# A change to a kernel

A Trainium2 kernel in Tile. Each change is traced through the code before it is run; then its result is given, and at the end why.

## The inputs

From the reference program:

~~~python
D_MODEL = 1024
BATCH = 1
SEQ = 512
DEPTH = 1
DEC_BATCH = 8
DEC_SEQ = 4
PAST_LEN = 4096
PAGE_SIZE = 128
D_RNN = D_MODEL
N_LRU_BLOCKS = 8
LRU_BLOCK = D_RNN // N_LRU_BLOCKS
CONV_LRU = 4
LRU_C = 8.0
N_HEADS = 8
N_KV = 2
HEAD_DIM = D_MODEL // N_HEADS
WINDOW = 128
N_BUCKETS = 32
MAX_EXACT = N_BUCKETS // 2
MAX_DISTANCE = 128
D_FF = 4 * D_MODEL
CONV_FF = 3
EPS = 1e-6
Q_COLS = N_HEADS * HEAD_DIM
KV_COLS = N_KV * HEAD_DIM
IN_COLS = D_RNN + Q_COLS + 2 * KV_COLS + 2 * D_MODEL
kernel_name = "hawk_swa_sink_convffn_step"
_drawn_inputs = setup_inputs
def setup_inputs(seed: int = 0) -> dict:
    key = jax.random.key(seed)
    ks = jax.random.split(key, 32)
    nrm = lambda k, shape, s: s * jax.random.normal(k, shape, jnp.float32)
    u = jax.random.uniform(ks[20], (DEPTH, D_RNN), jnp.float32, 0.9, 0.999)
    sa = u ** (1.0 / LRU_C)
    return {
        "x_prompt": nrm(ks[0], (BATCH, SEQ, D_MODEL), 1.0),
        "x_sample": nrm(ks[1], (DEC_BATCH, DEC_SEQ, D_MODEL), 1.0),
        "state_lru_h": nrm(ks[2], (DEPTH, DEC_BATCH, D_RNN), 0.5),
        "state_lru_conv": nrm(ks[3], (DEPTH, DEC_BATCH, CONV_LRU - 1, D_RNN), 1.0),
        "cache_win_k": nrm(ks[4], (DEPTH, DEC_BATCH, WINDOW, N_KV, HEAD_DIM), 1.0),
        "cache_win_v": nrm(ks[5], (DEPTH, DEC_BATCH, WINDOW, N_KV, HEAD_DIM), 1.0),
        "state_ffn_conv": nrm(ks[6], (DEPTH, DEC_BATCH, CONV_FF - 1, 2 * D_FF), 1.0),
        "norm_mix_pre": 1.0 + nrm(ks[7], (DEPTH, D_MODEL), 0.05),
        "norm_mix_post": 1.0 + nrm(ks[8], (DEPTH, D_MODEL), 0.05),
        "norm_ffn_pre": 1.0 + nrm(ks[9], (DEPTH, D_MODEL), 0.05),
        "norm_ffn_post": 1.0 + nrm(ks[10], (DEPTH, D_MODEL), 0.05),
        "w_in": nrm(ks[11], (DEPTH, D_MODEL, IN_COLS), D_MODEL ** -0.5),
        "conv_lru_w": nrm(ks[12], (DEPTH, CONV_LRU, D_RNN), CONV_LRU ** -0.5),
        "conv_lru_b": nrm(ks[13], (DEPTH, D_RNN), 0.01),
        "lru_wr": nrm(ks[14], (DEPTH, N_LRU_BLOCKS, LRU_BLOCK, LRU_BLOCK), LRU_BLOCK ** -0.5),
        "lru_br": nrm(ks[15], (DEPTH, D_RNN), 0.1),
        "lru_wi": nrm(ks[16], (DEPTH, N_LRU_BLOCKS, LRU_BLOCK, LRU_BLOCK), LRU_BLOCK ** -0.5),
        "lru_bi": nrm(ks[17], (DEPTH, D_RNN), 0.1),
        "lru_lambda": jnp.log(sa) - jnp.log1p(-sa),
        "w_lru_o": nrm(ks[18], (DEPTH, D_RNN, D_MODEL), D_RNN ** -0.5),
        "w_attn_o": nrm(ks[19], (DEPTH, Q_COLS, D_MODEL), Q_COLS ** -0.5),
        "w_out": nrm(ks[21], (DEPTH, D_MODEL, D_MODEL), D_MODEL ** -0.5),
        "attn_sink": nrm(ks[22], (DEPTH, N_HEADS), 1.0),
        "rel_bias": nrm(ks[23], (N_BUCKETS, N_HEADS), 0.5),
        "w_up": nrm(ks[24], (DEPTH, D_MODEL, 2 * D_FF), D_MODEL ** -0.5),
        "ffn_conv_w": nrm(ks[25], (DEPTH, CONV_FF, 2 * D_FF), CONV_FF ** -0.5),
        "ffn_conv_b": nrm(ks[26], (DEPTH, 2 * D_FF), 0.01),
        "w_down": nrm(ks[27], (DEPTH, D_FF, D_MODEL), D_FF ** -0.5),
    }
def setup_inputs(seed=0):
    import zlib
    import numpy as np
    out = dict(_drawn_inputs(seed))
    spreads = {}
    factors = {'ffn_conv_b': 6.958}
    for name, (base, spread) in spreads.items():
        noise = np.random.default_rng([zlib.crc32(name.encode()), seed]).standard_normal(out[name].shape)
        drawn = base * np.exp(spread * noise) if base else spread * noise
        out[name] = __import__('jax').numpy.asarray(drawn.astype(out[name].dtype))
    for name, factor in factors.items():
        out[name] = (out[name] * factor).astype(out[name].dtype)
    return out
~~~

## The kernel

This version passes the check below. Parts that the changes do not touch are left out, as marked.

~~~python
import math
from contextlib import ExitStack
import numpy as np
import concourse.bass as bass
import concourse.tile as tile
from concourse import mybir
from concourse.masks import make_identity
from concourse._compat import with_exitstack
F32 = mybir.dt.float32
F32R = mybir.dt.float32r
AF = mybir.ActivationFunctionType
ALU = mybir.AluOpType
AX = mybir.AxisListType
P = 128
D = 1024
KD = D // P
SEQ = 512
DB = 8
DT = 4
NS = DB * DT
NT = SEQ + NS
HALF = ((0, 256), (256, NT))
HALF2 = ((0, 272), (272, NT))
HN = 272
BP = SEQ - HN
NH = 8
NKV = 2
HD = 128
WIN = 128
NBK = 32
# ... lines 31 to 33 left out
NEG = -1.0e30
EPS = 1e-6
SCALE = HD ** -0.5
SKEY = 2 * WIN + NKV * NS
# ... lines 38 to 59 left out
FB = (1.0,)
LASTS = 4
HELD = 5
TY = 1
TX = 4
DNS = 5
LAST_PLACES = {29: ('p3', 'p1', 'a22'), 30: ('p3', 'p1', 'a22'), 31: ('p1', 'a22')}
FIRST = 5
# ... lines 68 to 74 stand in the diff
def _bucket(d):
    n = np.maximum(d, 0)
    nf = np.maximum(n, 1).astype(np.float32)
    large = 16 + (np.log(nf / np.float32(16)) / np.float32(math.log(8.0)) * np.float32(16)).astype(np.int32)
    return np.where(n < 16, n, np.minimum(large, NBK - 1))
def _shape_constants():
    t = np.arange(WIN)
    ohp = np.zeros((NBK, WIN), np.float32)
    ohp[_bucket(WIN - 1 - t), t] = 1.0
    ohs = np.zeros((DT, NBK, SKEY), np.float32)
    msk = np.full((2, DB // 2, NH, DT, SKEY), NEG, np.float32)
    for tq in range(DT):
        for kv in range(NKV):
            hs = slice(4 * kv, 4 * kv + 4)
            for j in range(WIN):
                dd = tq + WIN - j
                if 0 <= dd < WIN:
                    ohs[tq, _bucket(np.array(dd)), kv * WIN + j] = 1.0
                    msk[:, :, hs, tq, kv * WIN + j] = 0.0
            for b in range(DB):
                for tk in range(DT):
                    dd = tq - tk
                    if 0 <= dd < WIN:
                        col = 2 * WIN + kv * NS + b * DT + tk
                        ohs[tq, _bucket(np.array(dd)), col] = 1.0
                        msk[b // 4, b % 4, hs, tq, col] = 0.0
    hsel = np.zeros((NH, DB // 2, NH, DT), np.float32)
    for h in range(NH):
        hsel[h, :, h, :] = 1.0
    return {
        "c_ohp": ohp,
        "c_ohs": ohs.reshape(DT * NBK, SKEY),
        "c_msk": msk.reshape(2, P, SKEY),
        "c_hsel": hsel.reshape(NH, P),
    }
@with_exitstack
def hawk_step(ctx, tc, I, O):
    nc = tc.nc
    act, dve, pool, pe = nc.scalar, nc.vector, nc.gpsimd, nc.tensor
    keep = ctx.enter_context(tc.tile_pool(name="const", bufs=1))
    sp = ctx.enter_context(tc.tile_pool(name="slots", bufs=S_BUFS))
    wp = ctx.enter_context(tc.tile_pool(name="wsplit", bufs=W_BUFS))
    tp = ctx.enter_context(tc.tile_pool(name="temps", bufs=T_BUFS))
    rp = ctx.enter_context(tc.tile_pool(name="raw", bufs=RAW_BUFS))
    smp = ctx.enter_context(tc.tile_pool(name="small", bufs=4))
    psm = ctx.enter_context(tc.tile_pool(name="psm", bufs=3, space=bass.MemoryType.PSUM))
    psx = ctx.enter_context(tc.tile_pool(name="psx", bufs=5, space=bass.MemoryType.PSUM))
# ... lines 122 to 124 left out
    cp = mixer.enter_context(tc.tile_pool(name="mixer_const", bufs=1))
    mixer.enter_context(tc.manual_schedule(engines={act.engine, dve.engine, pool.engine}))
    def S(name, dt=F32):
        return sp.tile([P, SLOT], dt, tag="s", name=name)
    def T(name, dt=F32):
        return tp.tile([P, FLAT + 4], dt, tag="t", name=name)
    def RAW(name):
        return rp.tile([P, D], F32, tag="raw", name=name)
    def PM(name):
        return psm.tile([P, 512], F32, tag="mm", name=name)
    def PX(name):
        return psx.tile([P, 512], F32, tag="aux", name=name)
    def SM(name, shape, tag="sm"):
        return smp.tile(shape, F32, tag=tag, name=name)
    def f32(ap):
        return ap.bitcast(F32)
    def mm(out, l, r, start, stop):
        pe.matmul(out, l, r, start=start, stop=stop)
    def sub(out, a, b):
        dve.tensor_tensor(out=out, in0=a, in1=b, op=ALU.subtract)
    def mul(out, a, b):
        dve.tensor_tensor(out=out, in0=a, in1=b, op=ALU.mult)
    def add(out, a, b):
# ... lines 148 to 154 stand in the diff
    def sides():
        for e in sorted((e for e in side if e[0] <= now[0]), key=lambda e: e[:2]):
            try:
                e[0] = now[0] + (next(e[2]) or 1)
            except StopIteration:
                side.remove(e)
    def tick(target=0, dt=1):
        now[0] += dt
# ... lines 163 to 171 stand in the diff
            f()
        last.clear()
# ... lines 174 to 183 stand in the diff
    def wsrc(key):
        kind = key[0]
        if kind in ("wr", "wi"):
            return I["lru_" + kind][0, 4 * key[1]:4 * key[1] + 4].rearrange("n c d -> c n d")
        w = {"in": w_in, "lo": I["w_lru_o"][0], "ao": I["w_attn_o"][0], "out": I["w_out"][0]}[kind]
        c = key[-1]
        return w[:, c * P:(c + 1) * P].rearrange("(k p) n -> p k n", p=P)
    qkv_order = (16, 18, 8, 9, 10, 11, 17, 19, 12, 13, 14, 15)
    order = [("in", c) for c in qkv_order]
    order += [("in", c) for c in range(8)]
    order += [("in", 28 + c) for c in range(5)] + [("wg", 0)] + [("in", 28 + c) for c in range(5, 8)]
    order += [("ao", c) for c in range(8)] + [("wg", 1)]
    order += [("in", 20 + c) for c in range(8)]
    order += [("lo", c) for c in range(8)]
    order += [("out", c) for c in range(8)]
    wpos = {k: i for i, k in enumerate(order)}
    in_slots = {("out", c) for c in range(3, 8)} | {("in", c) for c in qkv_order[3:FIRST]}
    wraw, wunits, wnext = {}, {}, [0]
    def wname(i):
        return "_".join(str(z) for z in order[i])
    def wload(i):
        key = order[i]
        raw = wraw[i] = rp.tile([P, KD, P], F32, tag="raw", name="raw_" + wname(i))
        if key[0] == "wg":
            for z, nme in enumerate(("lru_wr", "lru_wi")):
                nc.sync.dma_start(out=raw[:, 4 * z:4 * z + 4, :],
                                  in_=I[nme][0, 4 * key[1]:4 * key[1] + 4].rearrange("n c d -> c n d"))
        else:
            nc.sync.dma_start(out=raw, in_=wsrc(key))
    def wclaim(target):
        target = min(target, 2 * len(order))
        for i in range(len(wraw), min(len(order), (target + 1) // 2 + 2)):
            if target:
                wload(i)
# ... lines 218 to 224 stand in the diff
            if order[i] in in_slots:
                t_ = S(f"w{x}{u}_{wname(i)}", F32R)[:, 0:512]
                t_ = t_.rearrange("p (k n) -> p k n", k=4)
            else:
# ... lines 229 to 235 stand in the diff
        (eng or dve).tensor_tensor(out=hl[1], in0=raw, in1=f32(hl[0]), op=ALU.subtract)
    def upto(key, a, look):
        return 2 * (wpos[key] + look) + a + 1
    class Full:
        def __init__(self, name, half=HALF):
            self.name, self.half, self.t = name, half, {}
        def alloc(self, k):
            new = S if k or self.name not in APART else (lambda nm, dt: cp.tile([P, SLOT], dt, name=nm))
            self.t[k] = (new(f"{self.name}H{k}", F32R), new(f"{self.name}L{k}", F32R))
            return self.t[k]
        def get(self, k, a, j):
            lo, hi = self.half[a]
            return self.t[k][j][:, lo:hi]
    class Pairs:
        half = HALF2
        def __init__(self, name):
            self.name, self.t = name, {}
        def get(self, k, a, j):
# ... lines 254 to 259 stand in the diff
            wh, wl = (wunits[2 * wpos[key] + k // 4][j][:, k % 4, :] for j in range(2))
            xh, xl = X.get(k, a, 0), X.get(k, a, 1)
            mm(ps[:, :n], wh, xh, k == 0, False)
            mm(ps[:, :n], wh, xl, False, False)
            mm(ps[:, :n], wl, xh, False, k == KD - 1)
    def step(key, X, a, done, target=None, look=2, quick=False):
        first_ = key == order[0] and a == 0
        ps = first_ps if first_ else PM("pm" + "_".join(str(z) for z in key) + f"_{a}")
        if first_:
            pass
        elif quick:
            mmhalf(ps, key, X, a, range(4))
            now[0] += 0.5
# ... lines 273 to 282 stand in the diff
    TOK = [(i * P, P, xp[i * P:(i + 1) * P, :]) for i in range(4)] + [(SEQ, NS, xs)]
    rows_a = cp.tile([32, P], F32, name="rows_a")
    act.dma_start(out=rows_a[0:8, :], in_=I["norm_mix_pre"].rearrange("o (k p) -> (o k) p", p=P))
    warm = keep.tile([P, 1], F32, name="warm")
    act.activation(warm, epst, AF.Sqrt)
    xt = {}
    def xload(i, halves=(0, 1)):
        t0, n, src = TOK[i]
        for z in halves:
            xt[i, z] = S(f"x{i}_{z}")
            nc.sync.dma_start(out=xt[i, z][:n, 0:512], in_=src[:, 512 * z:512 * z + 512])
    raw0 = wraw[0] = rp.tile([P, KD, P], F32, tag="raw", name="raw_" + wname(0))
    for z in range(2):
        xload(0, (z,))
# ... lines 297 to 310 stand in the diff
        nc.sync.dma_start(out=rows_a[r:r + 8, :], in_=I[nme].rearrange("o (k p) -> (o k) p", p=P))
    pv = keep.tile([P, 96], F32, name="pv")
# ... lines 313 to 319 stand in the diff
    for z in range(KEEP):
        dummy(z)
    G_PRE, G_POST, G_FPRE, G_FPOST, C_W, C_B, C_BR, C_BI, C_LAM = 0, 8, 16, 24, 32, 64, 72, 80, 88
    def newton_rstd(r, v, s_, sq):
        act.activation(s_, sq, AF.Sqrt, scale=1.0 / D, bias=epst)
        dve.tensor_scalar(v, sq, 1.0 / D, EPS, ALU.mult, ALU.add)
        dve.reciprocal(r, s_)
        mul(s_, r, r)
        stt(s_, s_, -0.5, v, ALU.mult, ALU.mult)
        stt(r, s_, 1.5, r, ALU.add, ALU.mult)
    h = Full("h")
    for k in range(KD):
        h.alloc(k)
    ss = cp.tile([P, 4, 5], F32, name="ss")
    dve.memset(ss, 1.0)
    def xsquare(i, z, on_act):
        n = TOK[i][1]
        j_, x_, o_ = T(f"jk{i}_{z}")[:n, 0:512], xt[i, z][:n, 0:512], ss[:n, z, i:i + 1]
        if on_act:
            act.activation(j_, x_, AF.Square, accum_out=o_)
        else:
            dve.scalar_tensor_tensor(out=j_, in0=x_, scalar=1.0, in1=x_, op0=ALU.mult, op1=ALU.mult, accum_out=o_)
    def xsquares(i):
        xsquare(i, 0, True)
        xsquare(i, 1, False)
# ... lines 345 to 351 left out
    def hsplit(k, a, ps):
        g = pv[:, G_PRE + k:G_PRE + k + 1]
        act.activation(h.get(k, a, 0), ps, AF.Copy, scale=g)
        stt(h.get(k, a, 1), ps, g, f32(h.get(k, a, 0)), ALU.mult, ALU.subtract)
    xsquare(0, 0, True)
    xsquare(1, 0, False)
    act.copy(pv[:, 0:8], ps0[:, 0:8])
    u0, u1 = wclaim(2)
    first_ps = PM("pm_first")
    def first_mm(k, i0, i1, start=False, stop=False):
        mm(first_ps[:, :256], wunits[k // 4][i0][:, k % 4, :], h.get(k, 0, i1), start, stop)
    ps_ta = []
    def turn_a(z):
        for kk in (2 * z, 2 * z + 1):
# ... lines 366 to 388 stand in the diff
    def keep_a(k):
        act.copy(xn[k][:, 0:256], ps_ta[k // 2][:, k % 2 * 256:k % 2 * 256 + 256])
    def keep_b(k, ps):
        (dve.tensor_copy if k % 4 > 1 else act.copy)(xn[k][:, 256:NT], ps[:, :288])
    def put_away():
# ... lines 394 to 400 stand in the diff
            ps = PX(f"ps_tb{k}")
            for i in (2, 3, 4):
                t0, n, _ = TOK[i]
                pe.transpose(ps[:, t0 - 256:t0 - 256 + n], xtile(i, k), ident[:n, :n])
            tb.append(ps)
            last.append(lambda k=k, ps=ps: hsplit(k, 1, ps[:, :288]))
        last.extend(lambda k=k, ps=tb[k]: keep_b(k, ps) for k in ks)
    def roots(i0, i1):
        dg = T(f"dg_{i0}")
        t0 = TOK[i0][0]
        spans = [(TOK[i][0] - t0, TOK[i][1], i) for i in range(i0, i1)]
        n = spans[-1][0] + spans[-1][1]
        last.append(lambda: xrstd(i0, i1))
        for o, w, i in spans:
# ... lines 415 to 425 stand in the diff
        last.extend(lambda k=k: keep_a(k) for k in range(6))
        yield
        turn_b(range(4))
        last.extend(lambda k=k: keep_a(k) for k in (6, 7))
        yield
        turn_b(range(4, KD))
        last.extend(lambda i=i: xsquares(i) for i in (3, 4))
        yield
        yield from roots(2, 5)
        dve.tensor_scalar(rq, ss[:, 1, 0:4], SCALE, None, ALU.mult)
    rows_b = cp.tile([64, P], F32, name="rows_b")
    nc.sync.dma_start(out=rows_b[0:32, :], in_=I["conv_lru_w"].rearrange("o t (k p) -> (o t k) p", p=P))
    for r, nme in ((32, "conv_lru_b"), (40, "lru_br"), (48, "lru_bi"), (56, "lru_lambda")):
        nc.sync.dma_start(out=rows_b[r:r + 8, :], in_=I[nme].rearrange("o (k p) -> (o k) p", p=P))
    fv = keep.tile([P, 256], F32, name="fv")
    rows_f = cp.tile([P, 2, P], F32, name="rows_f")
    fw = I["ffn_conv_w"].rearrange("o t (k p) -> (o t k) p", p=P)
    nc.sync.dma_start(out=rows_f[:, 0, :], in_=fw[0:128, :])
    nc.sync.dma_start(out=rows_f[0:64, 1, :], in_=fw[128:192, :])
    nc.sync.dma_start(out=rows_f[64:128, 1, :], in_=I["ffn_conv_b"].rearrange("o (k p) -> (o k) p", p=P))
    cc = cp.tile([P, 8], F32, name="cc")
    cneg = cp.tile([P, 8], F32, name="cneg")
    la = cp.tile([P, 8], F32, name="la")
    lz = cp.tile([P, 8], F32, name="lz")
    lz2 = cp.tile([P, 8], F32, name="lz2")
    st_rows = [S(f"st_rows{z}") for z in range(2)]
    for z, t_ in enumerate(st_rows):
        zs = slice(512 * z, 512 * z + 512)
        nc.sync.dma_start(out=t_[0:24, 0:512], in_=I["state_lru_conv"][0, :, :, zs].rearrange("b i d -> (b i) d"))
        nc.sync.dma_start(out=t_[24:32, 0:512], in_=I["state_lru_h"][0, :, zs])
    stT = cp.tile([P, KD, 32], F32, name="stT")
    def params():
        ps = PX("ps_rows")
        pe.transpose(ps[:, 0:32], rows_a[:, :], ident[:32, :32])
        pe.transpose(ps[:, 32:96], rows_b[:, :], ident[:64, :64])
        pe.transpose(ps[:, 128:256], rows_f[:, 0, :], ident)
        pe.transpose(ps[:, 256:384], rows_f[:, 1, :], ident)
        px = PX("ps_st")
        for k in range(KD):
            pe.transpose(px[:, k * 32:(k + 1) * 32], st_rows[k // 4][:32, (k % 4) * P:(k % 4 + 1) * P], ident[:32, :32])
# ... lines 466 to 468 left out
        dve.tensor_copy(stT, px[:, 0:256].rearrange("p (k r) -> p k r", k=KD))
# ... lines 470 to 472 left out
        act.activation(la, la, AF.Exp, scale=-1.0)
# ... lines 474 to 476 left out
        pmul = lambda o, x, y: pool.tensor_tensor(out=o, in0=x, in1=y, op=ALU.mult)
        pmul(lz, lz, la)
        pmul(lz2, lz, lz)
        pool.tensor_scalar(cc, lz2, 1.0 / 17.0, 1.0 / 15.0, ALU.mult, ALU.add)
# ... lines 481 to 484 left out
        pool.tensor_scalar(la, lam, -1.0, 0.0, ALU.mult, ALU.max)
        pool.tensor_scalar(cc, cc, 2.0, None, ALU.mult)
        pool.tensor_tensor(out=cc, in0=cc, in1=la, op=ALU.add)
        pool.tensor_scalar(cneg, cc, -8.0, None, ALU.mult)
        pool.tensor_scalar(cc, cc, 8.0, None, ALU.mult)
        yield
    sinkb = cp.tile([P, NH], F32, name="sinkb")
    nc.sync.dma_start(out=sinkb, in_=I["attn_sink"].partition_broadcast(P))
    sink8 = cp.tile([NH, 1], F32, name="sink8")
    nc.sync.dma_start(out=sink8, in_=I["attn_sink"].rearrange("o h -> h o"))
    hsel = cp.tile([NH, P], F32, name="hsel")
    nc.sync.dma_start(out=hsel, in_=I["c_hsel"])
    sinkr = cp.tile([P, 1], F32, name="sinkr")
    lt = cp.tile([P, DB // 2, NH, DT], F32, name="lt")
    pool.memset(lt, 0.0)
    rel4 = cp.tile([P, NH], F32, name="rel4")
    for t in range(DT):
        nc.sync.dma_start(out=rel4[32 * t:32 * t + 32, :], in_=I["rel_bias"])
    biasS = cp.tile([P, 2, SKEY], F32, name="biasS")
# ... lines 504 to 517 stand in the diff
            for b in range(DB // 2):
                pool.tensor_copy(lt[32 * t:32 * t + 32, b, :, t], rel4[32 * t:32 * t + 32, :])
        ohs = T("ohs")[:, 0:SKEY]
        nc.sync.dma_start(out=ohs, in_=I["c_ohs"])
        mk = []
        for g in range(2):
            m_ = T(f"mk{g}")[:, 0:SKEY]
            nc.sync.dma_start(out=m_, in_=I["c_msk"][g])
            mk.append(m_)
        yield 2
        ps = PX("ps_bs")
        mm(ps[:, 0:SKEY], lt.rearrange("p b h t -> p (b h t)"), ohs, True, True)
        mm(ps[:, 384:385], hsel, sink8, True, True)
# ... lines 531 to 535 left out
    def load_rep(hp):
        r = rscr[2 * hp:2 * hp + 2, :]
        pool.dma_start(out=rrep[hp], in_=bass.AP(r.tensor, r.offset, [[3 * WIN, 2], [0, P], [1, 3 * WIN]]))
    def load_btab(hp):
        bt = S(f"btab{hp}")[:, 0:512].rearrange("p (h j) -> p h j", h=2)
        src = rrep[hp][:, :, :]
        a = bass.AP(src.tensor, src.offset + WIN - 1, [[3 * WIN - 1, P], [3 * WIN * P, 2], [1, 2 * WIN]])
        pool.dma_start(out=bt, in_=a)
        btab[hp] = bt
    def cache_shift():
        for src, dst in (("cache_win_k", "s_win_k"), ("cache_win_v", "s_win_v")):
            act.dma_start(out=O[dst][0, :, 0:WIN - DT, :, :].rearrange("b j k d -> b (j k d)"),
                           in_=I[src][0, :, DT:WIN, :, :].rearrange("b j k d -> b (j k d)"))
        yield
    qs = cp.tile([P, DB, NH, DT], F32, name="qs")
    kn = cp.tile([P, NKV, NS], F32, name="kn")
    vn = cp.tile([P, NKV, NS], F32, name="vn")
    Q, K, V, A = Full("q"), Full("k"), Full("v"), Full("a")
    def split_ps(X, k, a, ps, extra=()):
        n = HALF[a][1] - HALF[a][0]
        act.activation(X.get(k, a, 0), ps[:, :n], AF.Copy)
        for dst, src in extra:
            act.copy(dst, src)
        sub(X.get(k, a, 1), ps[:, :n], f32(X.get(k, a, 0)))
    def scaled(dst, ps, a):
        lo, hi = HALF[a]
        mul(dst, ps[:, :hi - lo], rep[:, lo:hi])
# ... lines 563 to 568 left out
    def k_out(kv, kt):
        px = PX(f"pk{kv}")
        pe.transpose(px[:, 0:P], kt, ident)
# ... lines 572 to 576 left out
    def k_done(kv, a, ps):
        t = T(f"ks{kv}_{a}")
        scaled(t[:, 0:HALF[a][1] - HALF[a][0]], ps, a)
        if a == 0:
            K.alloc(kv)
            last.append(lambda: split_ps(K, kv, a, t))
        else:
            kt = SM(f"klast{kv}", [P, P])
            last.append(lambda: split_ps(K, kv, a, t, [(kn[:, kv, :], t[:, 256:288]), (kt, t[:, 128:256])]))
            start_at(now[0] + 2, k_out(kv, kt))
    vtmp = {}
    def v_tok(kv, v):
        px = PX(f"pv{kv}")
        for n in range(4):
            pe.transpose(px[:, n * P:(n + 1) * P], v[:, n * P:(n + 1) * P], ident)
        yield
        vh, vl = V.alloc(kv)
        act.activation(vh[:, 0:512], px, AF.Copy)
# ... lines 595 to 599 left out
    def v_done(kv, a, ps):
        lo, hi = HALF[a]
        if a == 0:
            vtmp[kv] = T(f"v{kv}")
        v = vtmp[kv]
        scaled(v[:, lo:hi], ps, a)
        if a == 1:
            act.copy(vn[:, kv, :], v[:, SEQ:NT])
            start_at(now[0] + 1, v_tok(kv, v))
    def softmax_a(s3, nh, sink, nm):
        st = SM("st_" + nm, [P, 6, 2], "st")
        mx, ng, sm, dn, ex = (st[:, z, :nh] for z in range(5))
        dve.tensor_reduce(mx, s3, AX.X, ALU.max)
        dve.tensor_tensor(out=mx, in0=mx, in1=sink, op=ALU.max)
        dve.tensor_scalar(ng, mx, -1.0, None, ALU.mult)
        sub(dn, sink, mx)
        for j in range(nh):
            act.activation(s3[:, j, :], s3[:, j, :], AF.Exp, bias=ng[:, j:j + 1], accum_out=sm[:, j:j + 1])
        act.activation(ex, dn, AF.Exp)
        return sm, ex
    def softmax_b(s3, nh, sm, ex):
# ... lines 621 to 627 stand in the diff
            mul(qs[:, :, hd, :], qs[:, :, hd, :], r)
        yield
    pvps = {}
    def attn_unit(hp, n):
        kv, np_ = hp // 2, n // 2
        nk = 1 if n == 0 else 2
        w = nk * P
        k0 = (n + 1) * P - w
        kh, kl = (K.t[kv][j][:, k0:k0 + w] for j in range(2))
        ps = PX(f"psc{hp}_{n}")
        for j in range(2):
            qh, ql = (Q.t[2 * hp + j][z][:, n * P:(n + 1) * P] for z in range(2))
            o = ps[:, j * w:(j + 1) * w]
            mm(o, qh, kh, True, False)
            mm(o, ql, kh, False, False)
            mm(o, qh, kl, False, True)
        yield
        s = T(f"s{hp}_{n}")
        s3 = s[:, 0:2 * w].rearrange("p (h j) -> p h j", h=2)
        stt(s3, ps[:, 0:2 * w].rearrange("p (h j) -> p h j", h=2), rq[:, n:n + 1], btab[hp][:, :, 2 * WIN - w:2 * WIN],
            ALU.mult, ALU.add)
        se = softmax_a(s3, 2, sinkb[:, 2 * hp:2 * hp + 2], f"{hp}_{n}")
        yield
        softmax_b(s3, 2, *se)
        yield
        pt = PX(f"pt{hp}_{n}")
        for ch in range(nk):
            for j in range(2):
                pe.transpose(pt[:, (2 * ch + j) * P:(2 * ch + j + 1) * P], s3[:, j, ch * P:(ch + 1) * P], ident)
        yield
        tH, tL = T(f"tH{hp}_{n}", F32R), T(f"tL{hp}_{n}", F32R)
        act.activation(tH[:, 0:2 * w], pt[:, 0:2 * w], AF.Copy)
        sub(tL[:, 0:2 * w], pt[:, 0:2 * w], f32(tH[:, 0:2 * w]))
        yield
        if n % 2 == 0:
            pvps[hp] = PX(f"pvp{hp}_{np_}")
        pvp = pvps[hp]
        o = pvp[:, (n % 2) * 256:(n % 2 + 1) * 256]
        for ch in range(nk):
            vh, vl = (V.t[kv][z][:, k0 + ch * P:k0 + (ch + 1) * P] for z in range(2))
            th, tl = (x[:, ch * 256:(ch + 1) * 256] for x in (tH, tL))
            mm(o, vh, th, ch == 0, False)
            mm(o, vl, th, False, False)
            mm(o, vh, tl, False, ch == nk - 1)
        if n % 2 == 1:
            yield
            for j in range(2):
                hd = 2 * hp + j
# ... lines 676 to 678 left out
                oh, ol = (A.get(hd, 0, z) if np_ == 0 else A.t[hd][z][:, 256:512] for z in range(2))
                oh, ol = (x.rearrange("p (n q) -> p n q", n=2) for x in (oh, ol))
                act.activation(oh, src, AF.Copy)
                sub(ol, src, f32(oh))
    vnt = cp.tile([NKV * NS, HD], F32, name="vnt")
    pso = [None]
    def sample_rows():
        px = PX("pkn")
        pe.transpose(px[:64, 0:P], kn.rearrange("p k n -> p (k n)"), ident)
# ... lines 688 to 692 left out
        for t_, dst in ((knt, "s_win_k"), (vnt, "s_win_v")):
# ... lines 694 to 696 left out
    def sample_attn(g):
# ... lines 698 to 705 left out
        for half in range(2):
# ... lines 707 to 713 left out
        for half in range(2):
            kt = S(f"kcT{g}{half}")
            act.activation(kt[:, 0:512], pxs[half], AF.Copy)
            kcT.append(kt)
        yield
        ps = PX(f"pss{g}")
        qg = qs[:, 4 * g:4 * g + 4, :, :].rearrange("p b h t -> p (b h t)")
        mm(ps[:, 2 * WIN:SKEY], qg, kn.rearrange("p k n -> p (k n)"), True, True)
        for b in range(4):
            mm(ps[32 * b:32 * b + 32, 0:2 * WIN], qs[:, 4 * g + b, :, :].rearrange("p h t -> p (h t)"),
               kcT[b // 2][:, (b % 2) * 256:(b % 2) * 256 + 256], True, True)
        yield
        s = T(f"ss{g}")
        stt(s[:, 0:SKEY], ps[:, 0:SKEY], SCALE, biasS[:, g, :], ALU.mult, ALU.add)
        s3 = s[:, 0:SKEY].rearrange("p (o j) -> p o j", o=1)
        se = softmax_a(s3, 1, sinkr, f"smp{g}")
        yield
        softmax_b(s3, 1, *se)
        yield
        px = PX(f"pst{g}")
        pe.transpose(px[:, 0:P], s[:, 0:P], ident)
        pe.transpose(px[:, P:2 * P], s[:, P:2 * P], ident)
        pe.transpose(px[:64, 2 * P:3 * P], s[:, 2 * P:SKEY], ident)
        yield
        pt = T(f"spt{g}")
        dve.tensor_copy(pt[:, 0:2 * P], px[:, 0:2 * P])
        dve.tensor_copy(pt[:64, 2 * P:3 * P], px[:64, 2 * P:3 * P])
        po = PX(f"pso{g}")
        mm(po[:, 0:HD], pt[:64, 2 * P:3 * P], vnt, True, False)
        for kv in range(NKV):
            for b in range(4):
                mm(po[32 * b:32 * b + 32, 0:HD], pt[:, kv * P + 32 * b:kv * P + 32 * b + 32],
                   vraw[:, b, kv * HD:(kv + 1) * HD], False, kv == NKV - 1)
        yield
        so = T(f"so{g}")[:, 0:HD]
        dve.tensor_copy(so, po[:, 0:HD])
        yield
        px = PX(f"psot{g}")
        pe.transpose(px[:, 0:P], so, ident)
        yield
        ov = px[:, 0:P].rearrange("p (b h t) -> p b h t", b=4, h=NH)
        for hd in range(NH):
            oh, ol = (A.t[hd][z][:, SEQ + 16 * g:SEQ + 16 * g + 16].rearrange("p (b t) -> p b t", b=4)
                      for z in range(2))
            act.activation(oh, ov[:, :, hd, :], AF.Copy)
            sub(ol, ov[:, :, hd, :], f32(oh))
    stage = cp.tile([P, KD, 36], F32, name="stage")
    L = Full("l", HALF2)
    xrt, xc, rg, lt_t = {}, {}, {}, {}
    def xr_done(c, a, ps):
        if a == 0:
            xr = xrt[c] = T(f"xr{c}")
            pool.memset(xr[:, 0:3], 0.0)
            pool.tensor_copy(xr[:, SEQ + 3:SEQ + 3 + 7 * DB].rearrange("p (b i) -> p b i", b=DB)[:, :, 0:3],
                             stT[:, c, 0:24].rearrange("p (b i) -> p b i", b=DB))
            scaled(xr[:, 3:259], ps, 0)
            return
        xr = xrt[c]
        smpv = xr[:, SEQ + 3:SEQ + 3 + 7 * DB].rearrange("p (b i) -> p b i", b=DB)
        mul(xr[:, 259:515], ps[:, 0:256], rep[:, 256:512])
        mul(smpv[:, :, 3:7], ps[:, 256:288].rearrange("p (b t) -> p b t", b=DB),
            rep[:, SEQ:NT].rearrange("p (b t) -> p b t", b=DB))
# ... lines 776 to 782 stand in the diff
        for t in range(1, 4):
            wv = pv[:, C_W + 8 * t + c:C_W + 8 * t + c + 1]
            stt(xc[c][:, 0:FLAT], xr[:, t:t + FLAT], wv, xc[c][:, 0:FLAT], ALU.mult, ALU.add)
        pool.tensor_copy(stage[:, c, 0:3], xr[:, SEQ:SEQ + 3])
        pool.tensor_copy(stage[:, c, 3:27].rearrange("p (b i) -> p b i", b=DB), smpv[:, :, 4:7])
    def gates(c):
        xH, xL = T(f"xcH{c}", F32R), T(f"xcL{c}", F32R)
        act.activation(xH[:, 0:FLAT], xc[c][:, 0:FLAT], AF.Copy)
        sub(xL[:, 0:FLAT], xc[c][:, 0:FLAT], f32(xH[:, 0:FLAT]))
        rg[c] = cp.tile([P, SLOT], F32, name=f"rg{c}") if c < RG_APART else S(f"rg{c}")
        yield
        pss = []
        for z in range(2):
            wh, wl = (wunits[2 * wpos["wg", c // 4] + z][j][:, c % 4, :] for j in range(2))
            for a in range(2):
                f0 = slice(a * (FLAT // 2), (a + 1) * (FLAT // 2))
                ps = PX(f"pg{z}{a}_{c}")
                o = ps[:, :FLAT // 2]
                mm(o, wh, xH[:, f0], True, False)
                mm(o, wh, xL[:, f0], False, False)
                mm(o, wl, xH[:, f0], False, True)
                pss.append(ps)
        yield
        ig = T(f"ig{c}")
        for z, bcol, dst in ((0, C_BR, rg[c]), (1, C_BI, ig)):
            for a in range(2):
                f0 = slice(a * (FLAT // 2), (a + 1) * (FLAT // 2))
                act.activation(dst[:, f0], pss[2 * z + a][:, :FLAT // 2], AF.Sigmoid, bias=pv[:, bcol + c:bcol + c + 1])
        mul(xc[c][:, 0:FLAT], ig[:, 0:FLAT], xc[c][:, 0:FLAT])
    def lru_exp(c):
        r = rg[c][:, 0:FLAT]
        t1 = lt_t[c] = T(f"lt{c}")[:, 0:FLAT]
        act.activation(r_t := T(f"th{c}")[:, 0:FLAT], r, AF.Tanh, scale=cc[:, c:c + 1])
        act.activation(r, r, AF.Exp, scale=cneg[:, c:c + 1])
        a2 = t1
        pool.tensor_tensor(out=a2, in0=r, in1=r, op=ALU.mult)
        yield
        stt(t1, a2, 1.0, r_t, ALU.add, ALU.mult)
        dve.tensor_scalar(t1, t1, 0.0, None, ALU.max)
        pool.memset(t1[:, 0:1], 1.0)
    def lru_scan(c):
        r, t1, ix = rg[c], lt_t[c], xc[c]
        act.activation(t1, t1, AF.Sqrt)
        pool.tensor_tensor(out=ix[:, 0:FLAT], in0=ix[:, 0:FLAT], in1=t1, op=ALU.mult)
# ... lines 827 to 830 left out
        hs = T(f"hs{c}")
        dve.tensor_tensor_scan(hs[:, 0:FLAT], r[:, 0:FLAT], ix[:, 0:FLAT], 0.0, ALU.mult, ALU.add)
# ... lines 833 to 835 left out
        oh, ol = (x[:, SEQ:NT].rearrange("p (b t) -> p b t", b=DB) for x in (lh, ll))
        act.activation(lh[:, 0:SEQ], hs[:, 0:SEQ], AF.Copy)
        act.activation(oh, hv[:, :, 0:4], AF.Copy)
# ... lines 839 to 842 left out
    def lru_states():
        o_t = rp.tile([36, D], F32, tag="raw", name="lru_rows")
        for hf in range(2):
            px = PX(f"plr{hf}")
            for j in range(4):
                pe.transpose(px[:36, j * P:(j + 1) * P], stage[:, 4 * hf + j, :], ident)
            yield
            dve.tensor_copy(o_t[:, hf * 512:(hf + 1) * 512], px[:36, :])
        pool.dma_start(out=O["p_lru_conv"][0, 0], in_=o_t[0:3, :])
        pool.dma_start(out=O["s_lru_conv"][0].rearrange("b i d -> (b i) d"), in_=o_t[3:27, :])
        pool.dma_start(out=O["p_lru_h"][0], in_=o_t[27:28, :])
        pool.dma_start(out=O["s_lru_h"][0], in_=o_t[28:36, :])
        yield
    def once(f, *args):
        f(*args)
# ... lines 858 to 869 stand in the diff
    start_at(19, sample_rows())
    start_at(SAMPLE[0] - 4, scale_qs())
    for g in range(2):
        start_at(SAMPLE[g] - 3, sample_attn(g))
    for c in range(8):
        start_at(GATES[c], gates(c))
        start_at(EXPS[c], lru_exp(c))
        start_at(SCANS[c], lru_scan(c))
    handlers = {16: (k_done, 0), 17: (k_done, 1), 18: (v_done, 0), 19: (v_done, 1)}
    for hd in range(NH):
# ... lines 880 to 883 left out
    for z, c in enumerate(qkv_order[:FIRST]):
        step(("in", c), h, 0, in_done(c), target=2 * z + 4 if z + 2 <= FIRST else 2 * FIRST)
    for z, c in enumerate(qkv_order[:FIRST]):
        step(("in", c), h, 1, in_done(c), target=2 * FIRST + (0, 2, 4, 6, 6)[z])
    for c in qkv_order[FIRST:]:
# ... lines 889 to 891 left out
        for a in range(2):
            step(("in", c), h, a, lambda a, ps, c=c: xr_done(c, a, ps))
    sg, gl = {}, {}
    def gate_done(dst, c, name, raw):
        def f(a, ps):
            lo, hi = HALF[a]
            if a == 0:
# ... lines 899 to 905 stand in the diff
    for c in range(8):
        raw = 42 + 2 * c < GATES[0] + 1
        for a in range(2):
            step(("in", 28 + c), h, a, gate_done(sg, c, "ga", raw), look=1 if now[0] + 1 >= GATES[0] else 2)
        if raw:
            start_at(GATES[0] + c + 1, once(gate_later, sg, c))
    def ao_done(c):
        def f(a, ps):
            lo, hi = HALF[a]
            mul(sg[c][:, lo:hi], sg[c][:, lo:hi], ps[:, :hi - lo])
        return f
    for c in range(8):
        for a in range(2):
            step(("ao", c), A, a, ao_done(c), look=1 if now[0] + 1 <= GATES[3] + 2 else 2)
    for c in range(8):
        raw = 75 + 2 * c > GATES[7] + 1 and c < 7
        for a in range(2):
            step(("in", 20 + c), h, a, gate_done(gl, c, "gl", raw), look=1 if now[0] + 1 <= GATES[7] + 2 else 2)
        if raw:
            start_at(SCANS[7] + c - 1, once(gate_later, gl, c))
    start_at(now[0] + 8, lru_states())
    x1 = [S(f"x1_{k}") for k in range(KD)]
    def x_again():
        for k in range(KD):
            nc.sync.dma_start(out=x1[k][:, 0:NT], in_=xdram[k])
        yield
    start_at(now[0] + 3, x_again())
    M = Pairs("m")
    def lo_done(c):
        def f(a, ps):
            lo, hi = HALF2[a]
            g = gl[c][:, lo:hi]
            mul(g, g, ps[:, :hi - lo])
            pool.tensor_tensor(out=g, in0=g, in1=sg[c][:, lo:hi], op=ALU.add)
            def split_m():
                act.activation(M.get(c, a, 0), g, AF.Copy)
                sub(M.get(c, a, 1), g, f32(M.get(c, a, 0)))
            late.append(split_m)
# ... lines 944 to 948 left out
    def stats(acc, nch, nm, more=None):
        ps = PX("pst_" + nm)
        for z in range(nch):
            mm(ps[:, z:z + 1], acc[:, z * P:(z + 1) * P], ones[:, 0:1], z == 0, more is None and z == nch - 1)
        for z in range(nch if more is not None else 0):
            mm(ps[:, z:z + 1], more[:, z * P:(z + 1) * P], ones[:, 0:1], False, z == nch - 1)
# ... lines 955 to 958 left out
    def diag(r, n, nm):
        dg = T("dg_" + nm)
        for z in range((n + P - 1) // P):
            w = min(P, n - z * P)
            dve.tensor_scalar(dg[:, z * P:z * P + w], ident[:, :w], r[:, z:z + 1], None, ALU.mult)
        return dg
    def spread(dg, n, nm):
        rep = PX("rep_" + nm)
# ... lines 967 to 1004 left out
    def norm_chain(a, acc):
# ... lines 1006 to 1008 left out
        with tc.high_priority(offset=HP):
            r = stats(acc, nch, f"m{a}")
            yield YS[a]
            dg = diag(r, n, f"m{a}")
        yield YA[a]
        with tc.high_priority(offset=HP):
            rep = spread(dg, n, f"m{a}")
# ... lines 1016 to 1043 left out
        with tc.high_priority(offset=HP):
            r = stats(acc2, nch, f"f{a}")
            yield YS[a]
            dg = diag(r, n, f"f{a}")
        yield YB[a]
        with tc.high_priority(offset=HP):
            rep = spread(dg, n, f"f{a}")
# ... lines 1051 to 1108 left out
        def f(a, ps):
            lo, hi = HALF2[a]
            n = hi - lo
            act.activation(mt[c][:, lo:hi], ps[:, :n], AF.Copy)
            sq_sum(acc, mt[c][:, lo:hi], n, c == 0, f"wo{a}_{c}")
        return f
    QL = 32 // CH - 1
# ... lines 1116 to 1135 left out
    held = [x for x in halves_ if x[1] == QL - 1 and x[2] >= HELD and x[3] == 0]
# ... lines 1137 to 1144 left out
        if key[0] in "eq":
# ... lines 1146 to 1156 left out
        if key in raws:
# ... lines 1158 to 1172 left out
            raws[key] = raw = rp.tile([P, KD, P], F32, tag="raw", name=nm)
# ... lines 1174 to 1180 left out
        if key[0] in "eq":
# ... lines 1182 to 1202 left out
    def do_high(key):
        src, hl = source(key), []
# ... lines 1205 to 1213 left out
    def do_low(key):
        hl, src = usplit[key]
# ... lines 1216 to 1232 left out
    at, more = [0], [0]
# ... lines 1234 to 1257 left out
    def product(ps, ws, nm, start, stop):
        for k in range(4):
            wh, wl = (ws[j][:, k, :] for j in range(2))
# ... lines 1261 to 1306 left out
    turn, todo = [0], {}
# ... lines 1308 to 1311 left out
    def slot(k=1, lag=1, limit=10 ** 6):
# ... lines 1313 to 1351 left out
        ps, e = pst.setdefault(p_, {}), e_.setdefault(p_, {})
# ... lines 1353 to 1394 left out
    def down(q, c, a, done):
        lo, hi = HALF[a]
        ps = PM(f"pmdn_{q}_{c}_{a}")
        for k in range(CH):
            wh, wl = (usplit["dl", k, c // 4][j][:, c % 4, :] if q == QL else usplit["dn", q, c][j][:, k, :]
# ... lines 1400 to 1406 left out
        def f(a, ps):
            lo, hi = HALF[a]
            if q == 0:
                if a == 0:
                    ft[c] = S(f"ft{c}")
                act.activation(ft[c][:, lo:hi], ps[:, :hi - lo], AF.Copy)
            else:
                add(ft[c][:, lo:hi], ft[c][:, lo:hi], ps[:, :hi - lo])
# ... lines 1415 to 1455 left out
    at[0], s_ = nearly - AHEAD, 0
# ... lines 1457 to 1478 left out
    def finish_b(acc):
        lo, hi = HALF[1]
        n = hi - lo
        dg = diag(stats(acc, 3, "o1", sq7), n, "o1")
        yield FB[0]
        rep = spread(dg, n, "o1")
# ... lines 1485 to 1490 left out
    def rows_t(i):
        t0, nn, _ = TOK[i]
        dst = yp[t0:t0 + nn, :] if i < 4 else ys
# ... lines 1494 to 1503 left out
        def f(a, ps):
            lo, hi = HALF[a]
            n = hi - lo
            f_ = ft[c][:, lo:hi]
            add(f_, f_, ps[:, :n])
            if c < 7:
                sq_sum(acc, f_, n, c == 0, f"ft{a}_{c}")
            else:
                sq_sum(sq7, f_, n, True, "")
# ... lines 1513 to 1522 left out
    def tokens(i, kk):
        ps = PM(f"ptok{i}_{kk}")
        t = slice(i * P, (i + 1) * P)
        for k in range(CH):
            wh, wl = (usplit["dl", k, kk][j].rearrange("p k n -> p (k n)") for j in range(2))
# ... lines 1528 to 1549 left out
    def ends(z):
        ps = PM(f"pend{z}")
        o = ps[:, 0:256]
        for k in range(CH):
            wh, wl = (usplit["dl", k, 1][j].rearrange("p k n -> p (k n)")[:, 256 * z:256 * z + 256]
# ... lines 1555 to 1587 left out
        ps = tokens(i, kk)
# ... lines 1589 to 1632 left out
def kernel(**inputs):
# ... lines 1634 to 1636 left out
    arrays, I, O = {}, {}, {}
    for name in _INS:
        a = np.ascontiguousarray(inputs[name])
        arrays[f"in_{name}_dram"] = a
        I[name] = nc.dram_tensor(f"in_{name}_dram", a.shape, mybir.dt.from_np(a.dtype), kind="ExternalInput").ap()
    for name, a in _shape_constants().items():
        arrays[f"in_{name}_dram"] = a
        I[name] = nc.dram_tensor(f"in_{name}_dram", a.shape, mybir.dt.from_np(a.dtype), kind="ExternalInput").ap()
    for i, (name, shape) in enumerate(_OUTS):
        O[name] = nc.dram_tensor(f"out_{i}_dram", shape, F32, kind="ExternalOutput").ap()
# ... lines 1647 to 1650 left out
~~~

## The check

Each version is built for the chip and then run in the instruction-level simulator with its race detector on. The run must end, and the outputs must be finite and agree with the reference within bounds. A version can fail by a data race, a semaphore race, a deadlock, NaN or inf, wrong values, a read of memory that it has not written, or a refusal by the build. The simulator fills memory that was never written with NaN and refuses most reads of bytes that still belong to an earlier tile. Tile gives a tile its slot at its first write; tiles of one tag take their slots in the order in which the code first writes them, while other ready work may be reordered; a deadlock over slots is found when the kernel is built.

## Change 1, to the kernel above

~~~diff
--- before.py
+++ after.py
@@ -68,7 +68,8 @@
 ATTN = (8, 10, 12, 14, 16, 18, 20, 22, 24, 27, 30, 33, 36, 39, 42, 45)
 SAMPLE = (41, 46)
 WARM = 5
-KEEP = 2
+KEEP = 3
+FILL = 2
 GATES = (51, 53, 55, 57, 73, 74, 75, 76)
 EXPS = (58, 59, 60, 61, 78, 79, 80, 81)
 SCANS = (62, 63, 65, 67, 82, 83, 85, 86)
@@ -148,7 +149,7 @@
         dve.tensor_tensor(out=out, in0=a, in1=b, op=ALU.add)
     def stt(out, a, s_, b, op0, op1):
         dve.scalar_tensor_tensor(out=out, in0=a, scalar=s_, in1=b, op0=op0, op1=op1)
-    side, now, serial, late, last = [], [0], [0], [], []
+    side, now, serial, late, last, mids, after = [], [0], [0], [], [], [], []
     def start_at(t, gen):
         serial[0] += 1
         side.append([t, serial[0], gen])
@@ -163,9 +164,12 @@
         todo = late[:]
         late.clear()
         split = [wsplit_hi(u) for u in wclaim(target)]
-        sides()
         for f in todo:
             f()
+        sides()
+        for f in after:
+            f()
+        after.clear()
         for u in split:
             wsplit_lo(*u)
         for f in last:
@@ -174,10 +178,10 @@
     def flush():
         while side or late:
             tick()
+    ones = keep.tile([P, P], F32, name="ones")
+    pool.memset(ones, 1.0)
     ident = keep.tile([P, P], F32, name="ident")
     make_identity(nc, ident)
-    ones = keep.tile([P, P], F32, name="ones")
-    pool.memset(ones, 1.0)
     epst = keep.tile([P, 1], F32, name="epst")
     pool.memset(epst, EPS)
     w_in, w_up, w_dn = I["w_in"][0], I["w_up"][0], I["w_down"][0]
@@ -218,7 +222,7 @@
         got = list(range(wnext[0], target))
         wnext[0] = max(wnext[0], target)
         return got
-    def wsplit_hi(un):
+    def wsplit_hi(un, eng=None):
         i, u = un // 2, un % 2
         hl = []
         for x in "hl":
@@ -229,7 +233,10 @@
                 t_ = wp.tile([P, 4, P], F32R, tag="w", name=f"w{x}{u}_{wname(i)}")
             hl.append(t_)
         raw = wraw[i][:, 4 * u:4 * u + 4, :]
-        act.activation(hl[0], raw, AF.Copy)
+        if eng is None:
+            act.activation(hl[0], raw, AF.Copy)
+        else:
+            eng.tensor_copy(hl[0], raw)
         wunits[un] = hl
         return raw, hl
     def wsplit_lo(raw, hl, eng=None):
@@ -254,6 +261,17 @@
             if (k // 2, a) not in self.t:
                 self.t[k // 2, a] = [S(f"{self.name}{x}{k // 2}_{a}", F32R) for x in "HL"]
             return self.t[k // 2, a][j][:, (k % 2) * HN:(k % 2 + 1) * HN]
+    def mmhalf_low_last(ps, key, X, a):
+        wh, wl = ([wunits[2 * wpos[key] + k // 4][j][:, k % 4, :] for k in range(KD)] for j in range(2))
+        n = X.half[a][1] - X.half[a][0]
+        for k in range(KD):
+            mm(ps[:, :n], wh[k], X.get(k, a, 0), k == 0, False)
+            mm(ps[:, :n], wh[k], X.get(k, a, 1), False, False)
+        for f in mids:
+            f()
+        mids.clear()
+        for k in range(KD):
+            mm(ps[:, :n], wl[k], X.get(k, a, 0), False, k == KD - 1)
     def mmhalf(ps, key, X, a, ks=range(KD)):
         n = X.half[a][1] - X.half[a][0]
         for k in ks:
@@ -273,10 +291,14 @@
             sides()
             mmhalf(ps, key, X, a, range(4, 8))
             done(a, ps)
+        elif len(wunits) <= 2 * FIRST and a == 0 and key in order[1:3]:
+            mmhalf_low_last(ps, key, X, a)
         else:
             mmhalf(ps, key, X, a)
         tick(upto(key, a, look) if target is None else target, 0.5 if quick else 1)
-        if not quick:
+        if first_:
+            after.append(lambda: mids.insert(1, lambda: done(a, ps)))
+        elif not quick:
             (last if len(wunits) <= 2 * FIRST and a == 0 else late).append(lambda: done(a, ps))
     xp = I["x_prompt"][0]
     xs = I["x_sample"].rearrange("b t d -> (b t) d")
@@ -297,14 +319,14 @@
         xload(1, (z,))
         nc.sync.dma_start(out=raw0[:, 4 * z:4 * z + 4, :], in_=wsrc(order[0])[:, 4 * z:4 * z + 4, :])
     wload(1)
+    relx = cp.tile([NBK, NH], F32, name="relx")
+    nc.sync.dma_start(out=relx, in_=I["rel_bias"])
+    ohp = T("ohp")[:NBK, 0:WIN]
+    nc.sync.dma_start(out=ohp, in_=I["c_ohp"])
     xload(2)
     wload(2)
     xload(3)
     xload(4)
-    relx = cp.tile([NBK, NH], F32, name="relx")
-    nc.sync.dma_start(out=relx, in_=I["rel_bias"])
-    ohp = T("ohp")[:NBK, 0:WIN]
-    nc.sync.dma_start(out=ohp, in_=I["c_ohp"])
     wload(3)
     wload(4)
     for r, nme in ((8, "norm_mix_post"), (16, "norm_ffn_pre"), (24, "norm_ffn_post")):
@@ -313,7 +335,7 @@
     pw = PM("ps_warm")
     ps0 = PX("ps_rows_a0")
     def dummy(z):
-        mm(pw[:, (z % 4) * P:(z % 4 + 1) * P], ones, ident, True, True)
+        mm(pw[:, (z % 4) * P:(z % 4 + 1) * P], ones, ones, True, True)
     for z in range(WARM):
         dummy(z)
     pe.transpose(ps0[:, 0:8], rows_a[0:8, :], ident[0:8, 0:8])
@@ -366,23 +388,29 @@
             ps_ta.append(PX(f"ps_ta{kk}"))
             for q in range(4):
                 pe.transpose(ps_ta[-1][:, q * P:(q + 1) * P], xtile(q % 2, 2 * kk + q // 2), ident)
+    def first_low(z):
+        for k in range(4 * z, 4 * z + 4):
+            first_mm(k, 1, 0, stop=k == KD - 1)
     turn_a(0)
+    for z in range(FILL):
+        dummy(z)
     ks = (0, 2, 1, 3, 4, 6, 5, 7)
     for q, k in enumerate(ks):
-        if q == 4:
-            xsquare(1, 1, False)
-            wsplit_lo(*wsplit_hi(u1), eng=pool)
+        if q in (0, 4):
+            raw, hl = wsplit_hi((u0, u1)[q // 4], eng=dve)
         hsplit(k, 0, ps_ta[k // 2][:, k % 2 * 256:k % 2 * 256 + 256])
-        if q == 0:
-            wsplit_lo(*wsplit_hi(u0), eng=pool)
+        if q in (0, 4):
+            wsplit_lo(raw, hl, eng=pool)
         first_mm(k, 0, 0, start=q == 0)
-        if q:
+        if q not in (0, 4):
             first_mm(ks[q - 1], 0, 1)
-        if q == 2:
+        if q == 3:
+            first_mm(k, 0, 1)
+            first_low(0)
             turn_a(1)
     first_mm(ks[-1], 0, 1)
-    for k in range(KD):
-        first_mm(k, 1, 0, stop=k == KD - 1)
+    first_low(1)
+    xsquare(1, 1, False)
     xn = [S(f"xn{k}") for k in range(KD)]
     xdram = drp.tile([KD, P, NT], F32, name="xdram")
     tb = []
@@ -394,7 +422,7 @@
         for k in range(KD):
             pool.dma_start(out=xdram[k], in_=xn[k][:, 0:NT])
             yield
-    rep = S("rep")
+    rep = cp.tile([P, NT], F32, name="rep")
     rq = cp.tile([P, 4], F32, name="rq")
     def turn_b(ks):
         for k in ks:
@@ -415,11 +443,16 @@
             last.append(lambda o=o, w=w, i=i: dve.tensor_scalar(dg[:, o:o + w], ident[:, :w], ss[:, 1, i:i + 1], None,
                                                                 ALU.mult))
         yield
-        ps = PX(f"ps_rep{i0}")
-        mm(ps[:, 0:n], ones, dg[:, 0:n], True, True)
-        act.copy(rep[:, t0:t0 + n], ps[:, 0:n])
+        def spread_roots():
+            ps = PX(f"ps_rep{i0}")
+            mm(ps[:, 0:n], ones, dg[:, 0:n], True, True)
+            act.copy(rep[:, t0:t0 + n], ps[:, 0:n])
+        if i0:
+            spread_roots()
+        else:
+            mids.insert(0, spread_roots)
     def norms():
-        last.append(lambda: xsquare(0, 1, True))
+        xsquare(0, 1, True)
         yield from roots(0, 2)
         last.append(lambda: xsquares(2))
         yield
@@ -504,14 +537,14 @@
     rscr = drp.tile([NH, 3 * WIN], F32, name="rscr")
     rrep = [drp.tile([2, P, 3 * WIN], F32, name=f"rrep{hp}") for hp in range(4)]
     btab = {}
+    rvec = T("rvec")[:NH, 0:3 * WIN]
     def attn_tables():
+        pool.memset(rvec, NEG)
+        yield
         ps = PX("ps_ohp")
         mm(ps[:NH, 0:WIN], relx, ohp, True, True)
-        rvec = T("rvec")[:NH, 0:3 * WIN]
-        pool.memset(rvec, NEG)
-        yield
-        dve.tensor_copy(rvec[:, WIN:2 * WIN], ps[:NH, 0:WIN])
-        pool.dma_start(out=rscr, in_=rvec)
+        mids.append(lambda: dve.tensor_copy(rvec[:, WIN:2 * WIN], ps[:NH, 0:WIN]))
+        mids.append(lambda: pool.dma_start(out=rscr, in_=rvec))
         yield
     def sample_tables():
         for t in range(DT):
@@ -621,7 +654,7 @@
         add(sm, sm, ex)
         dve.reciprocal(sm, sm)
         for j in range(nh):
-            dve.tensor_scalar(s3[:, j, :], s3[:, j, :], sm[:, j:j + 1], None, ALU.mult)
+            after.append(lambda j=j: act.activation(s3[:, j, :], s3[:, j, :], AF.Copy, scale=sm[:, j:j + 1]))
     def scale_qs():
         r = rep[:, SEQ:NT].rearrange("p (b t) -> p b t", b=DB)
         for hd in range(NH):
@@ -776,7 +809,7 @@
         xc[c] = S(f"xc{c}")
         act.activation(xc[c][:, 0:FLAT], xr[:, 0:FLAT], AF.Identity, bias=pv[:, C_B + c:C_B + c + 1],
                        scale=pv[:, C_W + c:C_W + c + 1])
-        late.append(lambda: xr_taps(c))
+        after.append(lambda: xr_taps(c))
     def xr_taps(c):
         xr = xrt[c]
         smpv = xr[:, SEQ + 3:SEQ + 3 + 7 * DB].rearrange("p (b i) -> p b i", b=DB)
@@ -858,12 +891,12 @@
         yield
     start_at(1, norms())
     start_at(13, put_away())
-    start_at(3, attn_tables())
+    start_at(1, attn_tables())
     start_at(9, params())
     start_at(14, cache_shift())
     for hp in range(4):
-        start_at((4, 6, 13, 20)[hp], once(load_rep, hp))
-        start_at((5, 10, 17, 26)[hp], once(load_btab, hp))
+        start_at((3, 5, 11, 18)[hp], once(load_rep, hp))
+        start_at((4, 8, 15, 24)[hp], once(load_btab, hp))
     start_at(12, sample_tables())
     for u, (hp, n) in enumerate((hp, n) for hp in range(4) for n in range(4)):
         start_at(ATTN[u], attn_unit(hp, n))
@@ -899,7 +932,7 @@
                 dst[c] = S(f"{name}{c}")
             scaled(dst[c][:, lo:hi], ps, a)
             if a == 1 and not raw:
-                gate_later(dst, c)
+                start_at(now[0] + 1, once(gate_later, dst, c))
         return f
     def gate_later(dst, c):
         act.activation(dst[c][:, 0:NT], dst[c][:, 0:NT], AF.Sigmoid)
~~~

### Trace

1. Hunks in the diff's order.
 - Constants: `KEEP = 3`, `FILL = 2`.
 - New lists `mids` and `after`. `tick` now runs `late`, then `sides()`, then `after`, then the low splits, then `last`.
 - `ones` is made before `ident`.
 - `wsplit_hi` gains `eng`.
 - New `mmhalf_low_last` runs `mids` between its high and low passes. `step` uses it for `order[1:3]`, and defers the first product's `done` through `after` into `mids`.
 - The `relx` and `ohp` loads move earlier. `dummy` multiplies `ones` by `ones`.
 - The first product's prologue is reordered and gets `FILL` dummies.
 - `rep` moves from tag "s" to pool `cp`. The spread of `roots(0, 2)` goes into `mids` (one PX bank).
 - `attn_tables` puts its copy and its DMA into `mids` (one PX bank, `rvec`, `rscr`).
 - `softmax_b` scales on ACT through `after`. `xr_taps` goes through `after`.
 - Start times of the tables move. `gate_later` starts one tick later.

2. Operands. `eng.tensor_copy(hl[0], raw)` on VectorE reads SBUF fp32 and writes SBUF F32R, then `wsplit_lo(raw, hl, eng=pool)` reads both in SBUF. No GpSimd operand lies in PSUM. `act.activation(..., AF.Copy, scale=sm[:, j:j+1])` takes a `[P,1]` scale, a form the Trainium skill's ScalarE page gives for ACTIVATE. `ones` is written by `pool.memset(ones, 1.0)` ahead of the dummies. These close.

3. First product. For `ks = (0,2,1,3,4,6,5,7)`: q=0 issues k=0 high with `start`. q=1 issues k=2 high, then k=0 low part. q=2 issues k=1 high and k=2 low part. q=3 issues k=3 high, k=1 low part, k=3 low part, then `first_low(0)` for k=0..3. q=4 does not repeat k=3. q=5..7 cover 4, 6, 5, and the line after the loop covers 7. `first_low(1)` ends at k=7 with `stop`. There are 24 products, each once. `u0` is split before q=0 and `u1` before q=4, so weights precede their use.

4. Is `softmax_b`'s scaling late for the transposes? `after` is emptied in the same `tick`, and the unit resumes at `now[0] + 1`. On the quick path `sides()` runs at +0.5 and the closing `tick` at +1.0 drains `after` before the unit resumes at +1.5. `j=j` binds the index. This closes. `xr_taps` similarly lands in the same tick as `xr_done`, ahead of `gates`.

5. Ticks at the start, by hand.
 - Step 0 (`first_`): `tick` sets now=1. `sides()` runs `norms` (serial 1): `xsquare(0, 1, True)`, then `roots(0,2)` appends `xrstd` and the `dg` writes to `last` and yields. It then runs `attn_tables` (started at 1): `pool.memset(rvec, NEG)`, yield. `last` writes `dg`. Only then does `after.append(lambda: mids.insert(1, ...))` happen.
 - Step 1, key ("in",18): `wunits` holds 4, so `mmhalf_low_last` runs with `mids` empty. `tick` sets now=2. `norms` resumes: `mids.insert(0, spread_roots)`, then yields after appending `xsquares(2)`. `attn_tables` resumes: `ps = PX("ps_ohp")`, its `mm`, then two `mids.append`. `after` inserts `done` at index 1. So `mids = [spread_roots, done0, copy rvec, dma rscr]`.
 - Step 2, key ("in",8): `wunits` holds 6. High pass, then `mids` in that order, then low pass; `tick` sets now=3.

6. Does `done0` read `rep` before it is written? `k_done` calls `scaled`, which is `mul(dst, ps[:, :hi - lo], rep[:, lo:hi])` with 0:256. `spread_roots` writes `rep[:, 0:256]` just ahead. Does `load_rep(0)` at now=3 precede the `rscr` write? The DMA was issued in step 2 before that tick. Both orders are right as written.

7. The last takes the slot of `pw`, whose final write is a `FILL` dummy. `first_ps` is read by `done0` in step 2, ahead of step 3's tile. That closes for this tag.

8. Bank tag "aux", `psx` with `bufs=5`. Is there a slot for each PX at step 2? First writes in code order: `ps0`, `ps_ta0`, `ps_ta1`, `ps_ta2`, `ps_ta3` fill five slots. `ps0` is read by `act.copy(pv[:, 0:8], ps0[:, 0:8])` and goes free. The `ps_ta` tiles are not done with after `hsplit`: `keep_a` reads them by `act.copy(xn[k][:, 0:256], ps_ta[k // 2]...)`. Those calls enter `last` only on the third run of `norms`, at now=3, for k<6, and at now=4 for k=6 and 7. So all four are still held during step 2.

9. At now=2, `ps_ohp` takes the one free slot. Its only reader is `dve.tensor_copy(rvec[:, WIN:2 * WIN], ps[:NH, 0:WIN])`, now third in `mids`. `spread_roots`, first in `mids`, then asks for a sixth tile: `ps = PX(f"ps_rep{i0}")`, written by `mm(ps[:, 0:n], ones, dg[:, 0:n], True, True)`. It must wait for a release.

10. Which release can come? One route is `ps_ohp`, after the VectorE copy to `rvec`. `tc.manual_schedule(engines={act.engine, dve.engine, pool.engine})` encloses this code, so VectorE is taken to keep the written order. Ahead of that copy in VectorE's order stands `done0`'s `mul`, which reads `rep[:, 0:256]`. That waits on `act.copy(rep[:, t0:t0 + n], ps[:, 0:n])`, which waits on the matmul into `ps_rep0`, which waits for the slot.
 The other route is a `ps_ta` tile. Its last reader, `keep_a`, is an ACT copy written later than `act.copy(rep...)` in ACT's order, which waits on the same matmul. Both routes close on themselves.

11. Could reordering rescue it? First writes in one tag follow the code, so `ps_ohp` cannot yield its slot to `ps_rep0`. Before the change the spread ran at now=2 while `attn_tables` started at 3, so the single free slot served `ps_rep0` first, then `ps_ohp` after the ACT copy. The change reverses that order and puts `done0` between.

12. Remaining places: `rep` in `cp` adds 2176 bytes per partition there and removes a user of tag "s". `rvec` gets its slot at the memset in tick 1, before the copy and the DMA. `gate_later` deferred by one tick still precedes `ao_done` and `lo_done`, which come many ticks later. Nothing earlier than step 9 fails.

13. Weighing: the wait cycle over the five "aux" banks holds on every schedule that keeps VectorE and ScalarE in written order. The only unseen support is the exact meaning of `manual_schedule`. The forecast is a deadlock over slots, found at the build.

Verdict before the run: it deadlocks (chance of passing: 12 in 100).

### Result

The version deadlocked.

~~~text
DeadlockException: Deadlock detected!
Tile ps_rep0_384 (needed by I-385, InstMatmult from kernel.py::143) is waiting for a slot of tag 'aux' of pool 'psx' (bufs=5); all of that tag's slots are held by ps_ohp_359, ps_ta0_175, ps_ta1_180, ps_ta2_211, ps_ta3_216.
Tile raw_in_12_670 (needed by I-671, InstDMACopy from kernel.py::216) is waiting for a slot of tag 'raw' of pool 'raw' (bufs=5); all of that tag's slots are held by raw_in_10_134, raw_in_11_401, raw_in_17_447, raw_in_19_624, raw_in_9_132.
If the tiles on a line above must be live at the same time, raise bufs= for their tag or give some of them another tag.
  line 1680, in kernel: with tile.TileContext(nc) as tc:
~~~

## Trying a fix

Steps 8 to 11 found this fault: `ps_ohp_359` and `ps_ta0_175` to `ps_ta3_216` hold the five `aux` slots while I-385's `ps_rep0_384` waits. The raw line probably follows. `ps_ohp` must be first written after `ps_rep0`, so its matmul belongs in `mids`, beside its copy.

~~~diff
--- before.py
+++ after.py
@@ -542,7 +542,9 @@
         pool.memset(rvec, NEG)
         yield
-        ps = PX("ps_ohp")
-        mm(ps[:NH, 0:WIN], relx, ohp, True, True)
-        mids.append(lambda: dve.tensor_copy(rvec[:, WIN:2 * WIN], ps[:NH, 0:WIN]))
+        def bias_row():
+            ps = PX("ps_ohp")
+            mm(ps[:NH, 0:WIN], relx, ohp, True, True)
+            dve.tensor_copy(rvec[:, WIN:2 * WIN], ps[:NH, 0:WIN])
+        mids.append(bias_row)
         mids.append(lambda: pool.dma_start(out=rscr, in_=rvec))
         yield
~~~

`mids` becomes `spread_roots`, `done0`, `bias_row`, then the DMA. `ps_rep0` takes the slot of `ps0`; the ACT copy into `rep` frees it for `ps_ohp`, whose reader follows at once. Neither waits on the other, and at most five banks are live. At now=4, four `ps_tb` tiles and `ps_ta3` also make five. The risk is a hidden wait over tags "s" or "t", whose counts are not printed, since the `btab` loads come earlier. Chance of passing: 85 in 100.

The patched version read memory that it had not written, or went out of bounds.

~~~text
RuntimeError: Attempt to read data for sbuf tensor rep_256 (id: 61) accessed memory that's uninitialized
~~~

### A second try, on top of the first

The run shows the first fault gone and another one that it hid: the build ended, and a read of `rep_256` now meets bytes never written. `roots(2, 5)` queues its `dg` writes in tick 6 and fills `rep[:, 256:544]` from `sides()` in tick 7. The first second-half step, ("in", 16) with `a` = 1, ends with tick 6 and puts its `done` into `late`. Tick 7 used to run `sides()` ahead of `todo`; the change swapped them, so `k_done` multiplies by `rep[:, 256:544]` before the copy that writes it. A repair must put this one `done` behind `sides()`. `last` does so: after that step `wunits` holds 10, equal to `2 * FIRST`, so dropping `a == 0` from that test catches this step alone; the next has 12, and its `done` falls in tick 8. The swap itself stays.

~~~diff
--- before.py
+++ after.py
@@ -300,5 +300,5 @@
             after.append(lambda: mids.insert(1, lambda: done(a, ps)))
         elif not quick:
-            (last if len(wunits) <= 2 * FIRST and a == 0 else late).append(lambda: done(a, ps))
+            (last if len(wunits) <= 2 * FIRST else late).append(lambda: done(a, ps))
     xp = I["x_prompt"][0]
     xs = I["x_sample"].rearrange("b t d -> (b t) d")
~~~

In tick 7 `sides()` now writes the second part of `rep` before `last` runs `k_done(0, 1)`. The `split_ps` it appends is still reached by the loop over `last`, as in the first half, and `k_out` still starts at 9. The "mm" bank is still freed in tick 7. Left-out handlers and later phases that relied on `sides()` before `todo` are the remaining risk; the printed gate and attention consumers come later. Chance of passing: 85 in 100.

The patched version passed the check.

The run confirms both patches together: the banks no longer deadlock, and the read of `rep` follows its write. It does not test the second hunk alone; the run of the first hunk alone had ended the deadlock and then met the read. The patched version was not run on a chip. The first try's "Neither waits on the other" says too much: `ps_ohp` does wait for the bank that `ps_rep0` gives back, but `ps_rep0` no longer waits for `ps_ohp`, so there is no cycle. The pair cures the faults. It gives up the early `ohp` product, which now waits for a bank behind the spread, and puts one `done` behind `sides()` and the low splits. The printed lines show no other place to mend; for the left-out handlers and the unprinted slot counts, only the passing run speaks.

## Why change 1 failed

Two rules decide the first fault: `bufs=5` of `psx` in the code, and first writes of one tag in code order, from the check's text. VectorE and ScalarE keep their written order under `manual_schedule`, which the deadlock agrees with.

The second fault follows the check's rule on memory that a version has not written: a read written ahead of its first write finds nothing there. Tile derives waits from the order in which the code writes the accesses, so it adds none from an earlier read to a later write's data.

On a chip. The build stops while the instructions are being ordered, so no program exists and nothing reaches a chip.

The trace in hindsight. Steps 8 to 10 hold and decided the verdict; the first run's deadlock bears them out. Step 10 rested on the meaning of `manual_schedule`, which step 13 admitted was unseen; the message agrees with written order on ScalarE and VectorE. The 24 first products of step 3 and the 2176 bytes of step 12 recount correctly.

The trace did not foresee the `raw` wait, which is likely downstream, and it missed the second fault. Step 1 lists the new order in `tick`, but step 6 follows only `done0` and columns 0:256 of `rep`. The same question about columns 256:544 at tick 7 would have found it. The patched version passed once both were mended.

To carry over. When a change defers a tile's reader into a queue, count the live tiles of that tag at that tick and check whether any entry queued ahead of the reader needs another slot of the same tag. When it swaps two groups of calls in a tick, look for every value that one group writes and the other reads in the same tick.
